# A change to a kernel

A Trainium2 kernel in raw Bass. Each change is traced through the code before it is run; then its result is given, and at the end why.

## The inputs

From the reference program:

~~~python
D_MODEL = 1024
BATCH = 1
SEQ = 512
DEPTH = 2
HEAD_DIM = 64
A_WIDTH = D_MODEL // 2
A_HEADS = A_WIDTH // HEAD_DIM
CHUNK = 128
B_WIDTH = D_MODEL // 2
CONV_WIDTH = 31
IN_WIDTH = 2 * A_WIDTH + 2 * B_WIDTH
ATTN_HEADS = D_MODEL // HEAD_DIM
DILATED_PATTERNS = ((128, 1), (512, 4), (2048, 16))
BLOCK = 128
ROPE_THETA = 10000.0
D_FF = 2816
FFN_CONV_WIDTH = 3
EPS = 1e-6
NEG = -1e30
NSA_Q_HEADS = 6
NSA_KV_HEADS = 2
NSA_HPG = NSA_Q_HEADS // NSA_KV_HEADS
NSA_WIDTH = NSA_Q_HEADS * HEAD_DIM
N_BRANCH = 3
NSA_KV_COLS = N_BRANCH * 2 * NSA_KV_HEADS * HEAD_DIM
CMP_BLOCK = 32
CMP_STRIDE = 16
CMP_HIDDEN = 64
SEL_BLOCK = 64
SEL_TOP_N = 16
WINDOW = 512
FORCE_SCORE = 1.0e4
GLA_HEADS = 6
GLA_DK = 32
GLA_DV = 64
GLA_WIDTH = GLA_HEADS * GLA_DV
GLA_GATE_RANK = 16
GLA_GATE_NORM = 16.0
GLA_CHUNK = 64
POOL_WINDOWS = (2, 4, 8, 16)
POOL_GROUPS = 4
POOL_GROUP = 64
POOL_WIDTH = POOL_GROUPS * POOL_GROUP
MIX_WIDTH = NSA_WIDTH + GLA_WIDTH + POOL_WIDTH
D_FF_2 = 4 * D_MODEL
def setup_inputs(seed=0):
    out = dict(first_inputs(seed))
    for name, value in second_inputs(seed + 1).items():
        if name != "x":
            out[name + "_2"] = value
    return out
def setup_inputs(seed=0):
    import zlib
    import numpy as np
    out = dict(_drawn_inputs(seed))
    spreads = {}
    factors = {'even_norm_g': 2.928,
     'even_b_in': 2.966,
     'even_v_ln_g': 8.0,
     'even_v_ln_b': 8.0,
     'even_b_s': 5.792,
     'even_conv_ln_g': 4.707,
     'even_conv_ln_b': 5.315,
     'odd_norm_g': 8.0,
     'ffn_norm_g': 2.909,
     'ffn_conv_b': 2.888,
     'cmp_pos_2': 22.687,
     'gla_b_gate_2': 8.0,
     'gla_norm_g_2': 23.32,
     'pool_scale_2': 22.406,
     'cmp_w1_2': 2.687}
    for name, (base, spread) in spreads.items():
        noise = np.random.default_rng([zlib.crc32(name.encode()), seed]).standard_normal(out[name].shape)
        drawn = base * np.exp(spread * noise) if base else spread * noise
        out[name] = jnp.asarray(drawn.astype(out[name].dtype))
    for name, factor in factors.items():
        out[name] = (out[name] * factor).astype(out[name].dtype)
    return out
~~~

## The kernel

This version passes the check below. Parts that the changes do not touch are left out, as marked.

~~~python
from contextlib import ExitStack
import numpy as np
import concourse.bass as bass
from concourse import mybir
F32 = mybir.dt.float32
F32R = mybir.dt.float32r
I32 = mybir.dt.int32
ALU = mybir.AluOpType
ACT = mybir.ActivationFunctionType
AX = mybir.AxisListType
P = 128
T = 512
TT = T // P
D = 1024
DC = D // P
# ... lines 16 to 30 left out
HD = 64
PAIRS = D // P
NSA_PAIRS = 3
# ... lines 34 to 58 left out
O_QKV = F_DOWN[0] + FC
O_OUT = O_QKV + 3 * PAIRS
F_UP[1] = O_OUT + DC
# ... lines 62 to 66 left out
OUTS = {"even": (E_OUT, 4, 4), "f0": (F_DOWN[0], 0, FC), "odd": (O_OUT, 0, PAIRS), "f1": (F_DOWN[1], 0, FC)}
# ... lines 68 to 93 left out
TABLES = [("identity", P), ("ones", P), ("eps", 2), ("pick", TT), ("swap2", P), ("cumulate", P), ("head_mean", P),
# ... lines 95 to 107 left out
UNIT0 = [PAIRS, PAIRS + 2 * NSA_PAIRS]
# ... lines 109 to 131 left out
def make_tables():
    t = {}
    i = np.arange(P)
    t["identity"] = np.eye(P)
# ... lines 136 to 140 left out
    for base in (0, HD):
# ... lines 142 to 166 left out
    last = CMP_STRIDE * np.arange(N_CMP)[None, None, :] + CMP_BLOCK - 1
# ... lines 168 to 176 left out
def program(nc, wstream, xt, vecs, tables, spatial_w, spatial_b, gate_w, pool_w, cmp_w1, cmp_w2, cmp_p, out):
    with ExitStack() as ctx:
# ... lines 179 to 182 left out
        PS = ctx.enter_context(nc.psum_tensor("PS", [P, 8, T], F32))
# ... lines 184 to 198 left out
        def tab(name):
            at, w = TAB_AT[name]
            return TAB[:, at:at + w]
# ... lines 202 to 225 left out
        with ExitStack() as odd:
# ... lines 227 to 229 left out
            OH = sb("OH", [P, PAIRS, T], F32R, scope=odd)
            OL = sb("OL", [P, PAIRS, T], F32R, scope=odd)
            VRAW = sb("VRAW", [P, T], scope=odd)
            QR = sb("QR", [P, T], scope=odd)
            KR = sb("KR", [P, T], scope=odd)
# ... lines 235 to 238 left out
            VT = sb("VT", [P, TT, P], scope=odd)
# ... lines 240 to 353 left out
        o_v = sem("o_v")
        o_cos = sem("o_cos")
# ... lines 356 to 358 left out
        o_turn = sem("o_turn")
        o_vt = sem("o_vt")
        o_hi = sem("o_hi")
        o_lo = sem("o_lo")
# ... lines 363 to 365 left out
        at_p = sem("at_p")
# ... lines 367 to 467 left out
        def _(pool):
# ... lines 469 to 477 left out
            def fold(dst, src, last, ready, at):
                for n in range(1, last + 1):
                    pool.wait_ge(ready, at + n + 1)
                    ins = pool.tensor_tensor(dst, src[:, 0, :] if n == 1 else dst, src[:, n, :], ALU.add)
                    if n < last:
                        pool.drain()
# ... lines 484 to 493 left out
            for l in range(DEPTH2):
# ... lines 495 to 502 left out
                for n in range(2):
                    pool.wait_ge(z_kept, Z_TILES * l + Z_PU[n] + 1)
                    if n:
                        pool.drain()
                    src, width = PU[:, n, :], 1
                    for dst in (PA, PD) if n == 0 else (PA, PD, PA, PD):
                        first = 2 * width - 1
                        pool.tensor_tensor(dst[:, first:], src[:, first:], src[:, first - width:POOL_PAD + T - width], ALU.add)
                        pool.drain()
                        src, width = dst, 2 * width
                    for half, win in ((0, PA), (1, PD)):
                        rows = slice(half * HD, (half + 1) * HD)
                        early = tab("inv_count")[rows, n * POOL_PAD:(n + 1) * POOL_PAD]
                        pool.tensor_tensor(win[rows, 0:POOL_PAD], win[rows, POOL_PAD:2 * POOL_PAD], early, ALU.mult)
                        pool.drain()
                        pool.tensor_scalar(win[rows, 2 * POOL_PAD:], win[rows, 2 * POOL_PAD:],
                                           tab("inv_window")[rows, n:n + 1], None, ALU.mult)
                        pool.drain()
# ... lines 521 to 529 left out
        def _(act):
            def split_hi(i, c, first=False):
                b = c % 2
                act.wait_ge(w_loaded[b], 16 * (i + c // 2 + 1))
                if not first:
                    act.wait_ge(tile_done, 2 * i + c - 1)
                act.activation(WH[:, b, :], RAW[:, b, :], ACT.Copy).then_inc(w_hi, 1)
# ... lines 537 to 540 left out
            def bring_root(nm):
                n = NORM[nm][1]
                act.activation(WARM[:, n:n + 1], tab("ones")[:, 0:1], ACT.Sqrt)
            def root(nm, bank, width):
                n = NORM[nm][1]
                eps = tab("eps")[:, 1:2] if nm.startswith("ln") else tab("eps")[:, 0:1]
# ... lines 547 to 549 left out
            def rows_hi(buf, base):
                for n in range(DC):
                    act.wait_ge(n_row, base + n + 1)
                    act.activation(HH[:, n, :], buf[:, n, :], ACT.Copy).then_inc(h_hi, 1)
# ... lines 554 to 564 left out
            split_hi(0, 0, first=True)
# ... lines 566 to 568 left out
            split_hi(0, 1, first=True)
            root("even", 2, D)
            def products(first, last):
                for k in range(first, last):
# ... lines 573 to 576 left out
                    else:
                        if k > RING:
                            act.wait_ge(e_tap, k - RING)
                        ins = act.activation(Y[:, RING_AT + k % RING, :], src, ACT.Copy, scale=w)
                    ins.then_inc(e_prod, 1)
            for j in range(HC):
                split_hi(0, 2 * j + 2)
                split_hi(0, 2 * j + 3)
                for k in range(j * DIAG // HC, (j + 1) * DIAG // HC):
                    ins = act.activation(TAPD[:, k, :], tab("identity"), ACT.Identity,
# ... lines 587 to 600 left out
            def y_high(n):
                act.wait_ge(e_y, n + 1)
                act.activation(HH[:, n, :], Y[:, n, :], ACT.Copy).then_inc(h_hi, 1)
            for j in range(HC):
                s = 2 * HC + j
                split_hi(0, s + 2)
# ... lines 607 to 611 left out
            split_hi(0, 14)
# ... lines 613 to 619 left out
            split_hi(0, 15)
# ... lines 621 to 623 left out
            split_hi(0, 16)
            gelu(14)
            products(28, TAPS)
            for t in range(TT):
                act.wait_ge(e_vt, t + 1)
                act.activation(VTOK[:, t, :], PS[:, TURN_BANK[t], :], ACT.Copy).then_inc(e_vtok, 1)
            split_hi(0, 17)
# ... lines 631 to 638 left out
            act.activation(RSTDV[:], PS[:, 7, :], ACT.Copy).then_inc(e_wide, 1)
            y_high(3)
            for n in range(HC):
                if n % 2 == 0:
                    split_hi(0, E_OUT + 2 + n // 2)
# ... lines 644 to 646 left out
                act.drain()
                act.activation(HH[:, HC + n, :], Y[:, HC + n, :], ACT.Copy).then_inc(h_hi, 1)
            split_hi(0, E_OUT + 4)
            act.wait_ge(r_loaded, 32)
            bring_root("f0")
            for j in range(4):
                split_hi(0, E_OUT + 5 + j)
# ... lines 654 to 661 left out
            def conv_ffn(l):
                base = F_UP[l] // 2
                cv = f"ffn_conv{l}"
                split_hi(base, 1)
# ... lines 666 to 675 left out
                def high(i):
                    act.wait_ge(f_mid, FC * l + i + 1)
                    act.activation(MH[:, bass.ds(i, 1), :], MID[:], ACT.Copy).then_inc(f_mhi, 1)
                split_hi(base, 2)
                last_tap(0, 0, first=True)
                split_hi(base, 3)
                last_tap(0, 1)
                gate(0)
                with act.Fori(1, FC) as i:
                    split_hi(base + i, 2)
                    last_tap(i, 0)
                    high(i - 1)
                    split_hi(base + i, 3)
# ... lines 689 to 693 left out
                for j in range(FC):
                    if j:
                        split_hi(0, F_DOWN[l] + j + 1)
# ... lines 697 to 710 left out
            def keep_pt(u, PT=PT):
                for part in range(2):
                    for e in range(2):
                        act.wait_ge(at_pt, 4 * u + 2 * part + e + 1)
                        act.activation(PT[:, e, TURNED_SBUF[part]], head_banks(e)[:, TURNED_PSUM[part]], ACT.Copy)\
                           .then_inc(at_ptc, 1)
            def moves(side, m, c):
                act.wait_ge(tile_done, O_QKV + 6 * m + c + 1)
                for head in range(0, P, HD):
                    for to, at in ((head, head + HD // 2), (head + HD // 2, head)):
                        ins = act.activation(RT[to:to + HD // 2, side, :], PS[at:at + HD // 2, c % 2, :], ACT.Copy)
                ins.then_inc(o_raw, 1)
            def keep_vt(j):
                act.wait_ge(o_turn, j + 1)
                act.activation(VT[:].rearrange("p (a b) c -> p a (b c)", a=2), PS[:, 4:8:3, T // 2:], ACT.Copy).then_inc(o_vt, 1)
            def high_q(j):
                act.wait_ge(o_rope, 2 * j + 2)
                for e in range(2):
                    own = slice(e * HD, (e + 1) * HD)
                    ins = act.activation(QS[own, e, :], QR[own, :], ACT.Copy, scale=-SCORE_SCALE)
                ins.then_inc(o_high, 1)
            def high_k(j):
                act.wait_ge(o_rope, 2 * j + 1)
                for e in range(2):
                    own, other = slice(e * HD, (e + 1) * HD), slice((1 - e) * HD, (2 - e) * HD)
                    act.activation(KS[own, e, :], KR[own, :], ACT.Copy)
                    ins = act.activation(KS[other, e, :], KR[own, :], ACT.Copy)
                ins.then_inc(o_high, 1)
            def heads_out(j):
                act.wait_ge(at_o, j + 1)
                act.activation(OH[:, bass.ds(j, 1), :], PS[:, 2, :], ACT.Copy).then_inc(o_hi, 1)
            base = O_QKV // 2
            split_hi(base, 1)
# ... lines 744 to 751 stand in the diff
            def pair_step(m, r, last=False):
                j = 2 * m + r
                c = 3 * r + 4
                moves(0, m, c - 1)
                exps(j)
                keep_vt(j)
                split_hi(base + 3 * m, c + 1)
                keep_pt(j)
                split_hi(base + 3 * m, c + 2)
                moves(1, m, c)
                if not last:
                    split_hi(base + 3 * m, c + 3)
                high_k(j + 1)
                high_q(j + 1)
                heads_out(j)
                if last:
                    split_hi(base + 3 * m, c + 3)
            with act.Fori(0, PAIRS // 2 - 1) as m:
                for r in range(2):
# ... lines 771 to 784 stand in the diff
            conv_ffn(1)
            split_hi(0, L_IN[0] + 1)
            root("final", 2, D)
            rows_hi(X, ROWS["final"])
            def layer_norm(nm, fill):
                bring_root(nm)
                squares(NB2, X, range(DC), n_cent, CENT[nm])
                root(nm, 3, D)
                bias = nm.replace("_", "_b")
                for n in range(DC):
                    act.wait_ge(n_row, ROWS[nm] + n + 1)
                    if fill is not None:
                        act.activation(HH[:, n, :], NB2[:, n, :], ACT.Identity, bias=vec(bias, n)).then_inc(h_hi, 1)
                    act.activation(X[:, n, :], NB2[:, n, :], ACT.Identity, bias=vec(bias, n)).then_inc(x_new, 1)
            def mix_layer(l):
                z0 = L_IN[l]
                def high_queries(jj):
                    act.wait_ge(r_done, 6 * l + 3 + jj)
                    act.wait_ge(*((g_ms, 3 * l + 1), (g_at, 3 * l + 3), (g_o, 3 * l + 3))[jj])
                    act.wait_ge(*((g_at, 3 * l + 2), (g_o, 3 * l + 2), (g_o, 3 * l + 3))[jj])
                    for e in range(2):
                        own = slice(e * HD, (e + 1) * HD)
                        ins = act.activation(ZS[own, Z_QS[jj][e], :], ZT[own, Z_Q[jj], :], ACT.Copy)
                    ins.then_inc(k_high, 1)
                def high_keys(b):
                    act.wait_ge(r_done, 6 * l + (2, 6)[b])
                    if b:
                        act.wait_ge(g_o, 3 * l + 3)
                    for e in range(2):
                        own = slice(e * HD, (e + 1) * HD)
                        ins = act.activation(keys_high(b, e, own), ZT[own, Z_KL[b], :], ACT.Copy)
                    ins.then_inc(k_own, 1)
                    act.wait_ge(k_own, 2 * l + b + 1)
                    for e in range(2):
                        own, other = slice(e * HD, (e + 1) * HD), slice((1 - e) * HD, (2 - e) * HD)
                        ins = act.activation(keys_high(b, e, other), keys_high(b, e, own).bitcast(F32), ACT.Copy)
                    ins.then_inc(k_high, 1)
                def hi(s):
                    split_hi(0, z0 + s)
                def take(s):
                    act.wait_ge(tile_done, z0 + s + 1)
                    ps = PS[:, z_bank(s), :]
                    if s == Z_GATE:
                        ins = act.activation(ZT[:, s, :], ps, ACT.Identity, bias=tab("bias_row"))
                    elif s in Z_PU:
                        act.wait_ge(m_zero, l + 1)
                        ins = act.activation(PU[:, Z_PU.index(s), POOL_PAD:], ps, ACT.Copy)
                    else:
                        ins = act.activation(ZT[:, s, :], ps, ACT.Copy, scale=-SCORE_SCALE if s in Z_Q else 1.0)
                    ins.then_inc(z_kept, 1)
                def gate_logs():
# ... lines 836 to 838 left out
                    act.drain()
                    act.activation(LS[:], LS[:], ACT.Exp, scale=-1.0)
                    act.drain()
# ... lines 842 to 846 left out
                def growth():
                    act.wait_ge(g_cum, l + 1)
                    act.activation(BC[:], PS[0:GK, 4:6, :], ACT.Copy, scale=1.0 / 16)
                    act.drain()
# ... lines 851 to 863 left out
                def keep_values(b):
                    act.wait_ge(v_turn, 2 * l + b + 1)
                    act.activation(VTS[:, b, :, :], PS[:, (3, 1)[b], :].rearrange("p (a b) -> p a b", a=TT), ACT.Copy)\
                       .then_inc(v_kept, 1)
                def keep_compressed():
                    act.wait_ge(c_kv, l + 1)
                    act.activation(KCS[:], PS[:, 5, 0:N_CMP], ACT.Copy)
                    act.wait_ge(m_zero, l + 1)
                    for i in range(TT):
                        ins = act.activation(VCS[CMP_ROW * i:CMP_ROW * i + N_CMP, i, :], PS[0:N_CMP, 6, 0:P], ACT.Copy)
# ... lines 874 to 877 left out
                def cmp_keep(jj):
                    act.wait_ge(c_t, NSA_PAIRS * l + jj + 1)
                    act.activation(PTC, PS[:, turned_bank(jj), 0:2 * P].rearrange("p (e t) -> p e t", e=2), ACT.Copy)\
# ... lines 881 to 885 left out
                def keep_gla_keys():
                    act.wait_ge(g_kt, l + 1)
                    view = KTOK[:].rearrange("p (a b) c -> p a (b c)", a=2)
                    act.activation(view[:, 0, :], PS[:, 4, 0:4 * GK], ACT.Copy)
                    act.activation(view[:, 1, :], PS[:, 7, 0:4 * GK], ACT.Copy).then_inc(g_ktok, 1)
                def keep_gla_values():
                    act.wait_ge(g_vt, l + 1)
                    for n in range(3):
                        ins = act.activation(GVTOK[:, :, n * P:(n + 1) * P],
                                             PS[:, 2 + n, :].rearrange("p (a b) -> p a b", a=TT), ACT.Copy)
                    ins.then_inc(g_vtok, 1)
                def gla_out(n):
                    act.wait_ge(g_o, 3 * l + n + 1)
                    act.activation(ZT[:, Z_GV + n, :], PS[:, 7, :], ACT.Copy)
                    act.activation(ZT[:, SQ[n], :], PS[:, 7, :], ACT.Square).then_inc(g_ok, 1)
                def gla_root(n):
                    act.wait_ge(g_ms, 3 * l + n + 1)
                    act.wait_ge(g_ki, l + 1)
                    act.activation(SD[n], PS[:, 4, :], ACT.Sqrt, bias=tab("eps")[:, 0:1]).then_inc(g_sd, 1)
                def bring_exp():
                    act.activation(WARM[:, 0:1], tab("ones")[:, 0:1], ACT.Exp)
# ... lines 907 to 909 left out
                def mix_high(c):
# ... lines 911 to 918 left out
                    act.activation(HH[:, c, :], mixed(c), ACT.Copy).then_inc(h_hi, 1)
# ... lines 920 to 1010 left out
            def square_ffn(l):
                for half in range(2):
                    up = L_IN[l] + Z_TILES + DC + half * 2 * F2H
                    done = F2C * l + F2H * half
                    with act.Fori(0, F2H // 2) as i:
                        for b in range(2):
                            act.wait_ge(tile_done, up + 2 * i + b + 1)
                            act.activation(RB[:, b, :], PS[:, b, :], ACT.Relu).then_inc(q_relu, 1)
                            split_hi(up // 2 + i, b + 2)
                            act.wait_ge(q_sq, done + 2 * i + b + 1)
                            act.activation(MH2[:, bass.ds(2 * i + b, 1), :], SB[:, b, :], ACT.Copy).then_inc(q_hi, 1)
                    last = l == DEPTH2 - 1 and half == 1
                    with act.Fori(1, F2H // 2 + (0 if last else 1)) as i:
                        for b in range(2):
                            split_hi((up + F2H) // 2 + i, b)
# ... lines 1026 to 1031 left out
        def _(pe):
            def project(i, c, bank=None):
                b = c % 2
                bank = b if bank is None else bank
                pe.wait_ge(w_lo, 2 * i + c + 1)
                for k in range(DC):
                    w = slice(k * P, (k + 1) * P)
                    pe.matmul(PS[:, bank, :], WH[:, b, w], HH[:, k, :], start=(k == 0), stop=False)
                    pe.matmul(PS[:, bank, :], WH[:, b, w], HL[:, k, :], start=False, stop=False)
                    last = pe.matmul(PS[:, bank, :], WL[:, b, w], HH[:, k, :], start=False, stop=(k == DC - 1))
                    if k == DC - 1:
                        last.then_inc(tile_done, 1)
# ... lines 1044 to 1056 left out
            def add_chunk(name, n, bank, high, low, ks=None):
                first, rows, count = OUTS[name]
                for k in range(count) if ks is None else ks:
                    slot, at = divmod(n * count + k, DC)
                    slot += first + rows
                    b, w = slot % 2, slice(at * P, (at + 1) * P)
                    pe.wait_ge(w_lo, slot + 1)
                    rh, rl = high[:, rows + k, :], low[:, rows + k, :]
                    pe.matmul(PS[:, bank, :], WH[:, b, w], rh, start=(rows + k == 0), stop=False)
                    pe.matmul(PS[:, bank, :], WH[:, b, w], rl, start=False, stop=False)
                    last = pe.matmul(PS[:, bank, :], WL[:, b, w], rh, start=False, stop=(k == count - 1))
                    if at == DC - 1:
                        last.then_inc(tile_done, 1)
                    elif k == count - 1:
                        last.then_inc(y_done, 1)
            def add_chunks(name, high, low, made, taken):
                for n in range(DC):
                    if n >= 4:
                        pe.wait_ge(x_ready, XR[taken] + n - 3)
                    if n == 0:
                        for k in range(OUTS[name][2]):
                            pe.wait_ge(made[0], made[1] + k + 1)
                            add_chunk(name, n, 4, high, low, (k,))
                    else:
                        add_chunk(name, n, 4 + n % 4, high, low)
            def sum_rows(buf, bank, waits, done):
                for q, (n, *wait) in enumerate(waits):
                    pe.wait_ge(*wait)
                    pe.matmul(PS[:, bank, :], tab("ones"), buf[:, n, :], start=(q == 0), stop=(q == len(waits) - 1))\
                      .then_inc(done, 1)
            def sum_squares(buf, n, bank, nm, final):
                pe.wait_ge(n_sq, NORM[nm][0] + n + 1)
                last = pe.matmul(PS[:, bank, :], tab("ones"), buf[:, n, :], start=(n == 0), stop=final)
                if final:
                    last.then_inc(n_sum, 1)
            def sum_folded(buf, nm):
                pe.wait_ge(n_part, PART[nm])
                pe.matmul(PS[:, 2, :], tab("ones"), buf[:, 0, :], start=True, stop=True).then_inc(n_sum, 1)
            def sum_last(bank, folded, buf, ready, at, nm, done):
                pe.wait_ge(n_part, PART[nm])
                pe.matmul(PS[:, bank, :], tab("ones"), folded, start=True, stop=False)
                pe.wait_ge(ready, at + DC)
                pe.matmul(PS[:, bank, :], tab("ones"), buf[:, DC - 1, :], start=False, stop=True).then_inc(done, 1)
            def sum_quarters(src, bank, ready, first, final):
                pe.wait_ge(*ready)
                for q in range(TT):
                    last = pe.matmul(PS[q * QUARTER:(q + 1) * QUARTER, bank, 0:P], tab("ones")[:, 0:QUARTER],
# ... lines 1104 to 1106 left out
            def widen(nm, bank):
                pe.wait_ge(n_inv, WIDE[nm])
                for q in range(TT):
                    pick = tab("pick")[:, q:q + 1].to_broadcast([P, P])
# ... lines 1111 to 1134 left out
            def tile(s):
                if s >= 2:
                    pe.wait_ge(e_z, s - 1)
                project(0, s)
# ... lines 1139 to 1159 left out
            for t in range(TT):
                for n in range(HC):
                    pe.wait_ge(e_vaff, n + 1)
                    last = pe.transpose(PS[:, TURN_BANK[t], n * P:(n + 1) * P], V[:, n, t * P:(t + 1) * P], tab("identity"))
# ... lines 1164 to 1182 left out
            for n in range(DC):
                if n == 0:
                    for k in range(4):
                        pe.wait_ge(h_lo, H_FILL["even_out"] + 4 + k + 1)
                        add_chunk("even", n, n, HH, HL, (k,))
                else:
                    add_chunk("even", n, n, HH, HL)
            def conv_ffn(l):
# ... lines 1191 to 1193 left out
                project(base, 1)
                with pe.Fori(1, FC) as i:
                    for b in range(2):
                        pe.wait_ge(f_z, 2 * FC * l + 2 * i + b - 1)
                        project(base + i, b)
# ... lines 1199 to 1214 left out
            def turn_p(u, PB=PB):
                for part, rows in enumerate(((2, 3), (0, 1))):
                    for e in range(2):
                        pe.wait_ge(at_p, 4 * u + 2 * part + e + 1)
                        for k, at in TURNED[part].items():
                            for i in rows:
                                if i >= k:
                                    last = pe.transpose(head_banks(e)[:, at:at + P],
                                                        PB[:, e, ROW_AT[i] + k * P:ROW_AT[i] + (k + 1) * P], tab("identity"))
                                    at += P
                        last.then_inc(at_pt, 1)
            def values(u, vt, PT=PT, bank=2):
                for part, rows in enumerate(((2, 3), (0, 1))):
                    pe.wait_ge(at_ptc, 4 * u + 2 * part + 2)
                    for k in TURNED[part]:
                        at = TURNED[part][k] - TURNED_PSUM[part].start + TURNED_SBUF[part].start
                        cols = slice(max(k, rows[0]) * P, (rows[1] + 1) * P)
                        for e in range(2):
                            last = pe.matmul(PS[e * HD:(e + 1) * HD, bank, cols], vt[:, k, e * HD:(e + 1) * HD],
                                             PT[:, e, at:at + cols.stop - cols.start], start=(part == 0 and k == 0),
                                             stop=(part == 1 and k == 1))
                last.then_inc(at_o, 1)
            base = O_QKV // 2
            def turn_v(j):
                pe.wait_ge(o_v, j + 1)
                for t in range(TT):
                    last = pe.transpose(PS[:, 4 + 3 * (t // 2), T // 2 + (t % 2) * P:T // 2 + (t % 2 + 1) * P],
                                        VRAW[:, t * P:(t + 1) * P], tab("identity"))
                last.then_inc(o_turn, 1)
            def pair_scores(j):
                def short(out, e, qs, ks, start):
                    own = slice(e * HD, (e + 1) * HD)
                    pe.matmul(out, QS[own, e, qs], KL[own, ks], start=start, stop=False)
                def full(out, e, qs, ks, stop):
                    return pe.matmul(out, QS[:, e, qs], KS[:, e, ks], start=False, stop=stop)
                pe.wait_ge(o_low, 2 * j + 2)
                scores(short, full, {})
# ... lines 1252 to 1259 stand in the diff
            pair_scores(0)
            def pair_step(m, r, last=False):
                j = 2 * m + r
                c = 3 * r + 4
                pe.wait_ge(o_v, j + 1)
                project(base + 3 * m, c)
                pe.wait_ge(o_vt, j + 1)
                turn_p(j)
                pe.wait_ge(o_cos, 2 * j + 3)
                project(base + 3 * m, c + 1)
                values(j, VT)
# ... lines 1271 to 1297 stand in the diff
            sum_quarters(NBF[:, 0, :], 2, (n_part, PART["final"]), True, False)
            sum_quarters(NBF[:, DC - 1, :], 2, (n_sq, NORM["final"][0] + DC), False, True)
            widen("final", 3)
            def layer_norm(nm):
                sum_last(0, MU[:], X, x_ready, XR[nm], nm, n_add)
                for n in range(DC):
                    sum_quarters(NB2[:, n, :], 3, (n_sq, NORM[nm][0] + n + 1), n == 0, n == DC - 1)
                widen(nm, 2)
            def mix_layer(l):
                z0 = L_IN[l]
                def tile(s):
                    if s >= 2:
                        kept(s - 1 if s >= Z_OG else s - 2)
                    if s in (Z_Q[2], Z_KW, Z_VW):
                        pe.wait_ge(r_done, 6 * l + 4 + s - Z_Q[2])
                    project(0, z0 + s, z_bank(s))
                def kept(s):
                    pe.wait_ge(z_kept, Z_TILES * l + s + 1)
                def gate_logits():
                    kept(Z_GATE)
                    for t in range(TT):
                        last = pe.transpose(PS[:, 6, t * P:(t + 1) * P], ZT[:, Z_GATE, t * P:(t + 1) * P], tab("identity"))
                    last.then_inc(g_gate, 1)
                    pe.wait_ge(m_loaded, M_LOADS * (l + 1))
                    for t in range(TT):
                        last = pe.matmul(PS[:, 2 + t // 2, (t % 2) * 2 * GK:(t % 2 + 1) * 2 * GK],
                                         ZT[0:RANK + 1, Z_GATE, t * P:(t + 1) * P], GW[:], start=True, stop=True)
                    last.then_inc(g_logit, 1)
                def cumulate():
                    pe.wait_ge(g_ls, l + 1)
                    for a in range(2):
                        for t in range(TT):
                            last = pe.matmul(PS[0:GK, 4 + a, t * P:(t + 1) * P], LS[:, t, a * GK:(a + 1) * GK], tab("cumulate"),
                                             start=True, stop=True)
                    last.then_inc(g_cum, 1)
                def swap(q):
# ... lines 1334 to 1336 left out
                    pe.matmul(PS[:, SWAPS[q][1], :], tab("swap2"), ZT[:, SWAPS[q][0], :], start=True, stop=True)\
# ... lines 1338 to 1346 left out
                def turn_values(b):
                    kept((Z_VS, Z_VW)[b])
                    for t in range(TT):
                        last = pe.transpose(PS[:, (3, 1)[b], t * P:(t + 1) * P], ZT[:, (Z_VS, Z_VW)[b], t * P:(t + 1) * P],
                                            tab("identity"))
# ... lines 1352 to 1371 left out
                def cmp_turn(jj):
                    pe.wait_ge(c_p, NSA_PAIRS * l + jj + 1)
                    for e in range(2):
                        last = pe.transpose(PS[:, turned_bank(jj), e * P:(e + 1) * P],
                                            PCB[:, e * TT:(e + 1) * TT, :].rearrange("p i n -> p (i n)"), tab("identity"))
# ... lines 1377 to 1401 left out
                def turn_gla_keys():
# ... lines 1403 to 1405 left out
                    for t in range(TT):
                        for a in range(2):
                            at = (t % 2) * 2 * GK + a * GK
                            last = pe.transpose(PS[:, 4 if t < 2 else 7, at:at + GK], GB[:, a, t * P:(t + 1) * P],
                                                tab("identity")[0:GK, 0:GK])
                    last.then_inc(g_kt, 1)
                def turn_gla_values():
# ... lines 1413 to 1415 left out
                    for n in range(3):
                        for t in range(TT):
                            last = pe.transpose(PS[:, 2 + n, t * P:(t + 1) * P], ZT[:, Z_GV + n, t * P:(t + 1) * P],
                                                tab("identity"))
# ... lines 1420 to 1465 left out
                def gla_squares(n):
# ... lines 1467 to 1469 left out
                    pe.matmul(PS[:, 4, :], tab("head_mean"), ZT[:, SQ[n], :], start=True, stop=True).then_inc(g_ms, 1)
# ... lines 1471 to 1558 left out
                for n in range(DC):
                    add_chunk(f"mix{l}", n, n, HH, HL)
            def square_ffn(l):
                for half in range(2):
                    up = L_IN[l] + Z_TILES + DC + half * 2 * F2H
                    done = F2C * l + F2H * half
                    if half:
                        for b in range(2):
                            pe.wait_ge(q_relu, done + b - 1)
                            project(up // 2, b)
                    else:
                        first_tiles(up // 2, H_FILL[f"up{l}"], 2)
                    with pe.Fori(1, F2H // 2) as i:
                        for b in range(2):
                            pe.wait_ge(q_relu, done + 2 * i + b - 1)
                            project(up // 2 + i, b)
# ... lines 1575 to 1581 left out
        def _(dve):
            def split_lo(i, c):
                b = c % 2
                dve.wait_ge(w_hi, 2 * i + c + 1)
                dve.tensor_tensor(WL[:, b, :], RAW[:, b, :], WH[:, b, :].bitcast(F32), ALU.subtract).then_inc(w_lo, 1)
# ... lines 1587 to 1591 left out
            def spread(nm, rstd=RSTD):
                dve.wait_ge(n_std, NORM[nm][1] + 1)
                dve.reciprocal(rstd[:], STD[:])
                dve.drain()
# ... lines 1596 to 1615 left out
            def add_chunk(name, n, scale=None):
                whole, count = CHUNK[name, n]
                dve.wait_ge(tile_done if whole else y_done, count)
                if scale is None:
                    ins = dve.tensor_tensor(X[:, n, :], X[:, n, :], PS[:, BANKS[name][n], :], ALU.add)
                else:
                    ins = dve.scalar_tensor_tensor(X[:, n, :], X[:, n, :], scale, PS[:, BANKS[name][n], :], ALU.mult, ALU.add)
                ins.then_inc(x_ready, 1)
            split_lo(0, 0)
# ... lines 1625 to 1627 left out
            split_lo(0, 1)
# ... lines 1629 to 1666 left out
            def step(s):
                normed(s)
                split_lo(0, s + 2)
            def mix_y(n):
# ... lines 1671 to 1674 left out
                dve.drain()
# ... lines 1676 to 1721 left out
            for n in range(HC):
                if n % 2 == 0:
                    split_lo(0, E_OUT + 2 + n // 2)
                low(Y, HC + n, H_FILL["even_out"])
            split_lo(0, E_OUT + 4)
            dve.wait_ge(r_loaded, 32)
            for j in range(4):
                split_lo(0, E_OUT + 5 + j)
                for n in ends("even", j):
                    add_chunk("even", n)
# ... lines 1732 to 1735 left out
            def conv_ffn(l):
                base = F_UP[l] // 2
                cv = f"ffn_conv{l}"
                split_lo(base, 1)
# ... lines 1740 to 1745 left out
                def taps(i, b):
                    w = VEC[:, bass.ds(VEC_AT[cv] + 8 * i + 4 * b, 4)]
                    dve.wait_ge(f_acc, 2 * FC * l + 2 * i + b + 1)
                    for back in (1, 2):
                        acc = ACCS[:, b, back:T]
                        ins = dve.scalar_tensor_tensor(acc, ZF[:, b, 0:T - back], w[:, 2 - back:3 - back], acc, ALU.mult, ALU.add)
                        if back == 1:
                            dve.drain()
# ... lines 1754 to 1764 left out
                for b in range(2):
                    normed(0, b, first=True)
                    split_lo(base, b + 2)
                    taps(0, b)
                def pair(i, first=False):
                    normed(i, 0)
                    split_lo(base + i, 2)
# ... lines 1772 to 1774 left out
                    split_lo(base + i, 3)
# ... lines 1776 to 1782 left out
                for j in range(FC):
                    if j:
                        split_lo(0, F_DOWN[l] + j + 1)
                    for n in ends(f"f{l}", j):
                        add_chunk(f"f{l}", n)
# ... lines 1788 to 1790 left out
            def maxima(u, mask, PB=PB, NEGMAX=NEGMAX, SUM=SUM):
                for q, i in enumerate(ROW_ORDER):
                    for e in range(2):
# ... lines 1794 to 1798 left out
                        dve.tensor_tensor_reduce(PB[:, e, row], head_banks(e)[:, row], tab(mask)[:, T - w:T], 1.0, 3.0e38,
                                                 ALU.add, ALU.min, NEGMAX[:, 4 * e + i:4 * e + i + 1]).then_inc(at_max, 1)
            def divide(u, gates=None, PB=PB, SUM=SUM, RCP=RCP):
                for part, rows in enumerate((slice(2, 4), slice(0, 2))):
# ... lines 1803 to 1805 left out
                    dve.drain()
                    if gates is not None:
                        dve.tensor_tensor(share, share, gates(rows), ALU.mult)
                        dve.drain()
# ... lines 1810 to 1815 left out
            def rope(dst, side, j, c):
                rope_cos(dst, side, j, c)
                rope_sin(dst, side)
            def rope_cos(dst, side, j, c):
                dve.wait_ge(o_raw, 2 * j + side + 1)
                dve.tensor_tensor(dst, PS[:, c % 2, :], COSR, ALU.mult).then_inc(o_cos, 1)
            def rope_sin(dst, side):
                dve.tensor_tensor(RT[:, side, :], RT[:, side, :], SINR, ALU.mult)
                dve.drain()
                dve.tensor_tensor(dst, dst, RT[:, side, :], ALU.add).then_inc(o_rope, 1)
            def low_q(j):
                dve.wait_ge(o_high, 2 * j + 2)
                for e in range(2):
                    own, other = slice(e * HD, (e + 1) * HD), slice((1 - e) * HD, (2 - e) * HD)
                    ins = dve.scalar_tensor_tensor(QS[other, e, :], QR[own, :], -SCORE_SCALE, QS[own, e, :].bitcast(F32),
                                                   ALU.mult, ALU.subtract)
                ins.then_inc(o_low, 1)
            def low_k(j):
                dve.wait_ge(o_high, 2 * j + 1)
                for e in range(2):
                    own = slice(e * HD, (e + 1) * HD)
                    ins = dve.tensor_tensor(KL[own, :], KR[own, :], KS[own, e, :].bitcast(F32), ALU.subtract)
                ins.then_inc(o_low, 1)
            def normed_v(m, c, b):
                dve.wait_ge(tile_done, O_QKV + 6 * m + c + 1)
                dve.tensor_tensor(VRAW[:], PS[:, b, :], RSTD[:], ALU.mult).then_inc(o_v, 1)
            def heads_low(j):
                dve.wait_ge(o_hi, j + 1)
                dve.tensor_tensor(OL[:, bass.ds(j, 1), :], PS[:, 2, :], OH[:, bass.ds(j, 1), :].bitcast(F32), ALU.subtract)\
                   .then_inc(o_lo, 1)
            split_lo(base, 1)
# ... lines 1847 to 1860 stand in the diff
                c = 3 * r + 4
                maxima(j, "dilated")
                rope_cos(KR[:], 0, j + 1, c - 1)
                divide(j)
                split_lo(base + 3 * m, c + 1)
                rope_sin(KR[:], 0)
                split_lo(base + 3 * m, c + 2)
# ... lines 1868 to 1879 stand in the diff
                    pair_step(m, r)
            pair_step(PAIRS // 2 - 1, 0, True)
            maxima(PAIRS - 1, "dilated")
# ... lines 1883 to 1891 stand in the diff
            spread_wide("final")
            rows(X, X, "final_norm_g", H_FILL["in0"])
            def layer_norm(nm, fill, slot=None):
                dve.wait_ge(n_add, ADD[nm])
                for n in range(DC):
                    dve.scalar_tensor_tensor(X[:, n, :], PS[:, 0, :], -1.0 / D, X[:, n, :], ALU.mult, ALU.add).then_inc(n_cent, 1)
                if slot:
                    split_lo(0, slot)
                spread_wide(nm)
                gain, bias = nm.replace("_", "_g"), nm.replace("_", "_b")
                for n in range(DC + 1):
                    if n < DC:
                        dve.scalar_tensor_tensor(NB2[:, n, :], X[:, n, :], vec(gain, n), PS[:, 2, :], ALU.mult, ALU.mult)\
                           .then_inc(n_row, 1)
                    if n and fill is not None:
                        dve.wait_ge(h_hi, fill + n)
                        dve.scalar_tensor_tensor(HL[:, n - 1, :], NB2[:, n - 1, :], vec(bias, n - 1), HH[:, n - 1, :].bitcast(F32),
                                                 ALU.add, ALU.subtract).then_inc(h_lo, 1)
            def mix_layer(l):
                z0 = L_IN[l]
                def lo(s):
                    split_lo(0, z0 + s)
                def kept(s):
                    dve.wait_ge(z_kept, Z_TILES * l + s + 1)
                def gate_logs():
                    dve.wait_ge(g_soft, l + 1)
                    ls = LS[:].rearrange("p (a b) c -> p a (b c)", a=2)
                    dve.scalar_tensor_tensor(ls, PS[:, 2:4, 0:4 * GK], 0.0, ls, ALU.min, ALU.subtract).then_inc(g_ls, 1)
                def chunked(x):
                    return x.rearrange("p a (c t) -> p a c t", t=GLA_CHUNK)
# ... lines 1922 to 1940 left out
                def turn(q):
                    dve.wait_ge(r_swap, 6 * l + q + 1)
                    z = ZT[:, SWAPS[q][0], :]
                    dve.tensor_tensor(z, z, tab("cos2"), ALU.mult)
                    dve.tensor_tensor(MU[:], PS[:, SWAPS[q][1], :], tab("sin2"), ALU.mult)
                    dve.drain()
                    dve.tensor_tensor(z, z, MU[:], ALU.add).then_inc(r_done, 1)
                    dve.drain()
# ... lines 1949 to 1976 left out
                def cmp_soft(jj):
# ... lines 1978 to 1981 left out
                    for e in range(2):
                        ins = dve.tensor_tensor(PC[:, e * TT:(e + 1) * TT, :],
                                                PS[:, (4, 7)[e], 0:TT * N_CMP].rearrange("p (i n) -> p i n", n=N_CMP),
                                                tab("cmp_mask").rearrange("p (i n) -> p i n", n=N_CMP), ALU.add)
                    ins.then_inc(c_sm, 1)
                    dve.drain()
                    dve.tensor_reduce(CM[:], PC, AX.X, ALU.min)
                    dve.drain()
                    dve.tensor_scalar(CM[:], CM[:], 1.0e20, None, ALU.min)
                    dve.drain()
# ... lines 1992 to 1995 left out
                def cmp_divide(jj):
# ... lines 1997 to 1999 left out
                    dve.drain()
                    dve.tensor_scalar(CS[:], CS[:], 1.0e-30, None, ALU.max)
                    dve.drain()
                    dve.reciprocal(CS[:], CS[:])
                    dve.drain()
# ... lines 2005 to 2007 left out
                    dve.drain()
                    share = CS[:].rearrange("p (q n) -> p q n", n=1).to_broadcast([P, 8, N_CMP])
                    dve.tensor_tensor(PC, PC, share, ALU.mult).then_inc(c_p, 1)
                def cmp_add(jj):
# ... lines 2012 to 2014 left out
                    dve.drain()
                def unit(k, slot=None):
# ... lines 2017 to 2020 left out
                    if slot:
                        lo(slot)
                def unit_add(k):
# ... lines 2024 to 2031 left out
                    dve.drain()
                def states():
                    dve.wait_ge(g_ds, l + 1)
                    for c in range(GLA_CHUNKS - 1):
# ... lines 2036 to 2042 left out
                        if c < GLA_CHUNKS - 2:
                            dve.drain()
                    ins.then_inc(g_st, 1)
                def mask_within(n):
# ... lines 2047 to 2050 left out
                    mask = tab("gla_mask").bitcast(I32).rearrange("p (a t) -> p a t", a=1).to_broadcast([P, TT, P])
# ... lines 2052 to 2055 left out
                def gla_scale(n):
                    o = ZT[:, Z_GV + n, :]
                    dve.scalar_tensor_tensor(o, o, vec(f"gla_norm_g{l}", n), RSTD[:], ALU.mult, ALU.mult)
                    dve.drain()
                def gla_invert(n):
                    dve.wait_ge(g_sd, 3 * l + n + 1)
                    dve.reciprocal(RSTD[:], SD[n])
                    dve.drain()
# ... lines 2064 to 2074 left out
                lo(2)
                lo(3)
                lo(4)
# ... lines 2078 to 2080 left out
                lo(5)
                blocks(1)
                lo(6)
                from_end()
                lo(7)
                lo(8)
                decay_keys()
                lo(9)
                decay_queries()
                inverse_keys()
                lo(10)
                lo(11)
                pool_scale(0)
                pool_scale(1)
                lo(12)
                lo(13)
                mask_within(0)
                states()
                lo(14)
                mask_within(1)
                turn(1)
                lo(15)
# ... lines 2103 to 2105 left out
                lo(16)
                low_queries(0)
                turn(3)
                unit(0, 17)
                low_queries(1)
                turn(4)
                unit_add(0)
                cmp_soft(0)
                unit(1, 18)
                low_queries(2)
                cmp_divide(0)
                turn(5)
                unit_add(1)
                cmp_soft(1)
                unit(2, 19)
                low_keys(1)
                cmp_divide(1)
                cmp_add(0)
                unit_add(2)
                cmp_soft(2)
                unit(3, 20)
                cmp_divide(2)
                cmp_add(1)
                unit_add(3)
                unit(4, 21)
                unit_add(4)
                unit(5, 22)
                mix_low(0)
                cmp_add(2)
                unit_add(5)
                for c in range(1, 4):
                    mix_low(c)
# ... lines 2138 to 2145 stand in the diff
                lo(Z_TILES + 5)
                for j in range(3):
                    lo(Z_TILES + 6 + j)
                    for n in ends(f"mix{l}", j):
                        add_chunk(f"mix{l}", n, ALPHA)
            def square_ffn(l):
                for half in range(2):
                    up = L_IN[l] + Z_TILES + DC + half * 2 * F2H
                    done = F2C * l + F2H * half
                    with dve.Fori(0, F2H // 2) as i:
                        for b in range(2):
                            dve.wait_ge(q_relu, done + 2 * i + b + 1)
                            dve.tensor_tensor(SB[:, b, :], RB[:, b, :], RB[:, b, :], ALU.mult).then_inc(q_sq, 1)
                            split_lo(up // 2 + i, b + 2)
                            dve.wait_ge(q_hi, done + 2 * i + b + 1)
                            dve.tensor_tensor(ML2[:, bass.ds(2 * i + b, 1), :], SB[:, b, :],
                                              MH2[:, bass.ds(2 * i + b, 1), :].bitcast(F32), ALU.subtract).then_inc(q_lo, 1)
                    last = l == DEPTH2 - 1 and half == 1
                    for j in range(F2H):
                        if j and not (last and j == F2H - 1):
                            split_lo(0, up + F2H + j + 1)
                        for n in ends(f"down{l}{half}", j):
                            add_chunk(f"down{l}{half}", n, None if half else ALPHA)
                    if not half:
                        split_lo(0, up + 2 * F2H + 1)
            for l in range(DEPTH2):
                mix_layer(l)
                layer_norm(f"ln1_{l}", H_FILL[f"up{l}"], L_IN[l] + Z_TILES + DC + 1)
                square_ffn(l)
                if l < DEPTH2 - 1:
# ... lines 2176 to 2187 left out
def lay_out(a):
# ... lines 2189 to 2194 left out
        both = np.stack([up[:, :FF].reshape(D, FC, P), up[:, FF:].reshape(D, FC, P)], 2).reshape(D, 2 * FF)
        return [_by_columns(both), _by_chunks(a["ffn_w_down"][l])]
    stream += ffn(0)
    qkv = a["odd_w_qkv"][0].reshape(D, 3, PAIRS, P)[:, [1, 0, 2]].transpose(0, 2, 1, 3).reshape(D, 3 * D)
    stream += [_by_columns(qkv), _by_chunks(a["odd_w_o"][0])]
    stream += ffn(1)
    for l in range(DEPTH2):
# ... lines 2202 to 2207 left out
        heads = q.reshape(D, 2, NSA_PAIRS, HD).transpose(0, 2, 1, 3).reshape(D, -1)
        threes = [np.concatenate([g[:, n * GK:(n + 1) * GK], none[:, :P - GK]], 1) for g in (gk, gq) for n in range(2)]
        head = [heads[:, n * P:(n + 1) * P] for n in range(NSA_PAIRS)]
# ... lines 2211 to 2263 left out
~~~

## The check

Each version is built for the chip and then run in the instruction-level simulator with its race detector on. The run must end, and the outputs must be finite and agree with the reference within bounds. A version can fail by a data race, a semaphore race, a deadlock, NaN or inf, wrong values, a read of memory that it has not written, or a refusal by the build. The simulator fills memory that was never written with NaN and refuses most reads of bytes that still belong to an earlier tile.

## Change 1, to the kernel above

~~~diff
--- before.py
+++ after.py
@@ -744,8 +744,8 @@
             moves(0, 0, 0)
             root("odd", 2, D)
             split_hi(base, 2)
+            split_hi(base, 3)
             moves(1, 0, 1)
-            split_hi(base, 3)
             high_k(0)
             high_q(0)
             split_hi(base, 4)
@@ -771,14 +771,13 @@
                     pair_step(m, r)
             pair_step(PAIRS // 2 - 1, 0, True)
             exps(PAIRS - 1)
-            act.wait_ge(o_turn, PAIRS)
-            act.activation(VT[:], PS[:, 1, :].rearrange("p (a b) -> p a b", a=TT), ACT.Copy).then_inc(o_vt, 1)
+            keep_vt(PAIRS - 1)
             keep_pt(PAIRS - 1)
             heads_out(PAIRS - 1)
             bring_root("f1")
             for n in range(DC):
-                if n:
-                    split_hi(0, O_OUT + n + 1)
+                if n < DC - 1:
+                    split_hi(0, O_OUT + n + 2)
                 new_x("f1", n)
                 high_scaled(n, "ffn_norm_g1")
                 square(NBF, n)
@@ -1252,8 +1251,7 @@
             first_tiles(base, H_FILL["odd"], 1)
             sum_folded(NBO, "odd")
             project(base, 1)
-            pe.wait_ge(o_cos, 1)
-            project(base, 2)
+            project(base, 2, 3)
             pe.wait_ge(o_cos, 2)
             project(base, 3)
             turn_v(0)
@@ -1271,27 +1269,26 @@
                 if not last:
                     pe.wait_ge(o_cos, 2 * j + 4)
                     project(base + 3 * m, c + 2)
-                    turn_v(j + 1)
+                turn_v(j + 1)
+                if last:
+                    pe.wait_ge(o_cos, 2 * PAIRS)
+                    pe.wait_ge(o_lo, PAIRS - 2)
+                    add_chunk("odd", 0, 0, OH, OL, range(0, 5))
                 pe.wait_ge(o_lo, j + 1)
                 pair_scores(j + 1)
             with pe.Fori(0, PAIRS // 2 - 1) as m:
                 for r in range(2):
                     pair_step(m, r)
             pair_step(PAIRS // 2 - 1, 0, True)
-            heads = range(PAIRS - 1)
-            pe.wait_ge(o_cos, 2 * PAIRS)
-            add_chunk("odd", 0, 0, OH, OL, heads)
-            pe.wait_ge(o_v, PAIRS)
-            for t in range(TT):
-                last = pe.transpose(PS[:, 1, t * P:(t + 1) * P], VRAW[:, t * P:(t + 1) * P], tab("identity"))
-            last.then_inc(o_turn, 1)
+            add_chunk("odd", 0, 0, OH, OL, (5, 6))
+            add_chunk("odd", 1, 1, OH, OL, range(0, 5))
+            pe.wait_ge(o_vt, PAIRS)
             turn_p(PAIRS - 1)
-            pe.wait_ge(o_vt, PAIRS)
             values(PAIRS - 1, VT)
-            add_chunk("odd", 1, 1, OH, OL, heads[:5])
+            add_chunk("odd", 1, 1, OH, OL, (5, 6))
             pe.wait_ge(o_lo, PAIRS)
             add_chunk("odd", 0, 0, OH, OL, (PAIRS - 1,))
-            add_chunk("odd", 1, 1, OH, OL, range(5, PAIRS))
+            add_chunk("odd", 1, 1, OH, OL, (PAIRS - 1,))
             for n, bank in zip(range(2, DC), (4, 5, 6, 7, 3, 2)):
                 add_chunk("odd", n, bank, OH, OL)
             conv_ffn(1)
@@ -1847,14 +1844,17 @@
             split_lo(base, 2)
             spread("odd")
             dve.tensor_tensor(COSR, tab("cos"), RSTD[:], ALU.mult)
+            dve.drain()
+            rope_cos(KR[:], 0, 0, 0)
+            rope_cos(QR[:], 1, 0, 1)
+            split_lo(base, 3)
             dve.tensor_tensor(SINR, tab("sin"), RSTD[:], ALU.mult)
             dve.drain()
-            rope(KR[:], 0, 0, 0)
-            rope(QR[:], 1, 0, 1)
-            split_lo(base, 3)
+            rope_sin(KR[:], 0)
+            rope_sin(QR[:], 1)
+            normed_v(0, 2, 3)
             low_k(0)
             low_q(0)
-            normed_v(0, 2, 0)
             split_lo(base, 4)
             def pair_step(m, r, last=False):
                 j = 2 * m + r
@@ -1868,12 +1868,11 @@
                 rope(QR[:], 1, j + 1, c)
                 if not last:
                     split_lo(base + 3 * m, c + 3)
-                    normed_v(m, c + 1, (c + 1) % 2)
+                normed_v(m, c + 1, (c + 1) % 2)
                 low_k(j + 1)
                 low_q(j + 1)
                 heads_low(j)
                 if last:
-                    normed_v(m, c + 1, (c + 1) % 2)
                     split_lo(base + 3 * m, c + 3)
             with dve.Fori(0, PAIRS // 2 - 1) as m:
                 for r in range(2):
@@ -1883,9 +1882,9 @@
             divide(PAIRS - 1)
             heads_low(PAIRS - 1)
             for n in range(DC):
-                if n:
-                    split_lo(0, O_OUT + n + 1)
                 add_chunk("odd", n)
+                if n < DC - 1:
+                    split_lo(0, O_OUT + n + 2)
                 low_scaled(n, "ffn_norm_g1", H_FILL["f1"])
             conv_ffn(1)
             split_lo(0, L_IN[0] + 1)
@@ -2138,8 +2137,8 @@
                 lo(23)
                 mix_low(4)
                 for n in range(3):
+                    lo(24 + n)
                     gla_invert(n)
-                    lo(24 + n)
                     gla_scale(n)
                     gla_gate(n)
                     mix_low(5 + n)
~~~

### Trace

1. The hunks, in order.
   - ACT prologue: `split_hi(base, 3)` moves ahead of `moves(1, 0, 1)`.
   - ACT tail: V of pair 7 is kept by `keep_vt(PAIRS - 1)` (banks 4 and 7) instead of from bank 1. The out-weight splits are `O_OUT + n + 2` for n < 7.
   - PE prologue: slot 2 goes to bank 3, and the `o_cos` 1 wait is gone.
   - PE last step and tail: `turn_v(7)` is unconditional, and chunks 0 and 1 (banks 0, 1) are split into pieces.
   - DVE prologue: cos before sin, and `normed_v(0, 2, 3)` before `low_k`.
   - DVE last step: `normed_v` comes earlier.
   - DVE tail: `split_lo` follows `add_chunk`.
   - DVE mix: `lo(24 + n)` precedes `gla_invert(n)`.

2. ACT prologue. `split_hi(base, 3)` waits `tile_done` >= O_QKV+2, the value `moves(1, 0, 1)` waits for. Tile 1 needs `w_lo` from `split_lo(base, 1)`, which DVE issues first. Nothing ACT now delays is needed for tile 1, so no cycle forms.

3. Slot 2 in bank 3: who else holds that bank? Slots 0 and 1 are in banks 0 and 1, and the folded sum is in bank 2. The f0 chunks use bank 4 and then 4+n%4. "even" chunk 3 used bank 3, but `add_chunks` of f0 follows that residual update long before. The inner lines of `conv_ffn` are left out, so their banks cannot be checked.
   The next writer is the scores. `pair_scores(0)` comes after `turn_v(0)` on PE, and `turn_v(0)` waits `o_v` >= 1, incremented by `normed_v(0, 2, 3)`, the sole reader of bank 3. The reuse is closed.

4. Does dropping `o_cos` 1 expose bank 0? Its next write is `project(base, 4)` in step 0, after `o_cos` >= 2. `rope_cos` waits for `o_raw`, so ACT's `moves` reads are finished too. Bank 1 is rewritten by slot 3 behind the same `o_cos` 2. Both close.

5. DVE prologue. COSR is written, `dve.drain()` follows, then both `rope_cos` read it. SINR is written and drained before `rope_sin`. KR and QR were written by cos before that drain. RT sides 0 and 1 were covered by `o_raw` 1 and 2. The Trainium skill warns that a same-engine read after write is unsafe without a wait; here each pair has a drain or a semaphore. `low_k` reads KR after `o_high` 1, which ACT gives after `o_rope` 1.
   Can it hang? `rope_cos(QR)` needs `o_raw` 2; ACT reaches it after `split_hi(base, 3)` and tile 1. `split_lo(base, 3)` needs that split. `normed_v` needs tile 2, whose `split_lo(base, 2)` is already issued. PE slot 3 needs `w_lo` 4 and `o_cos` 2, both before `normed_v`. All advance.

6. Middle trip, j = 2. The PE order still ends with values, the last project, `turn_v(3)`, `o_lo` wait, scores. DVE keeps its old order. The dedents alter nothing here.

7. Last step, m = 3, r = 0, j = 6, c = 4. Slot 22 (Q) goes to bank 0 and slot 23 (V) to bank 1. DVE `normed_v(3, 5, 1)` waits for tile 23. PE projects it after `o_cos` 15 and `o_vt` 7, neither of which needs `low_k(7)`.
   Does it overwrite VRAW too soon? Tile 23 follows `turn_v(6)` in PE order, and the Trainium skill states that PE matmuls complete in program order. Closed.

8. `turn_v(7)` writes the upper halves of banks 4 and 7. `keep_vt(6)` is behind `o_vt` 7. Both `keep_pt` parts are behind the `at_ptc` waits of `values(6)`. Scores 7 then leave those halves unread until `keep_vt(7)`, the same layout as in every loop trip; the PSUM page says `first_mm` clears bits, not data, so V survives. `keep_vt(7)` writes VT after `o_turn` 8, which follows `values(6)`, VT's last reader.

9. Chunk 0 early. `o_cos` 16 frees bank 0 from Q of pair 7. Heads 0 to 4 need `o_lo` 5, and the wait is 6. The weight is slot O_OUT (24 in this stream), from `split_lo(base + 9, 6)`, before `rope(QR)`. Heads 5 and 6 follow after `o_lo` >= 7. The k pieces are 0–4, 5–6, 7: start once at k=0, stop and `tile_done` at k=7.
   Chunk 1: bank 1 was read by `normed_v(7)`, covered by `o_v` 8 inside `turn_v(7)`. Its pieces are also 0–4, 5–6, 7. Its weight, slot 25, needs `split_hi(base + 9, 7)`, which waits for tile 23 and follows `heads_out(6)`. That needs `at_o` 7, already issued. No cycle.
   Bits: groups 0 and 1 are open in different banks while scores use other banks, so no `start` clears another group.

10. Tail. PE waits `o_vt` 8 before `turn_p(7)`. ACT reaches it through `exps(7)`, fed by scores 7 and `maxima(7)`, neither needing a later PE item. So ACT's read of banks 4 and 7 precedes the overwrite. `values(7)` still follows `o_vt` 8. Chunk 0 issues its final k before chunk 1's, so `tile_done` counts keep their order. Bank 2 is reused last, after `o_lo` 8.

11. Out-weight splits. The old n = 1..7 gave O_OUT+2..8; the new n = 0..6 gives O_OUT+2..8. At n=0 ACT waits `tile_done` O_OUT+1 (chunk 0), DVE adds chunk 0 and then splits slot +2, and PE can run chunk 2. At n=3 chunk 3's completion opens slot +5, while chunk 4 already has `w_lo` from n=2. At n=6 slot +8 needs chunk 6, split at n=4. At n=7 nothing is split. Counts match and no cycle arises.

12. Mix hunk. The ACT lines with `hi(24 + n)` are left out. `gla_invert(n)` contains a wait, a reciprocal and a drain, with no increment, so no engine could have depended on it to reach that split. Moving `lo` first adds no new dependency edge that could close a cycle. RSTD is now drained directly before `gla_scale`. `w_lo` may release PE earlier, but the reciprocal reads SD in ZT-side SBUF storage.

13. Correction to 12: SD's storage is not printed. It is written by ACT as `SD[n]`, and PE projections write only PSUM, so the earlier release cannot overwrite it directly.

14. Nothing followed leads to a failure. The riskiest new access is slot 2's projection into bank 3, closed toward the scores by `pe.wait_ge(o_v, j + 1)` in `turn_v(0)`. Next is `turn_v(7)` with `keep_vt(7)`, closed by `pe.wait_ge(o_vt, PAIRS)`. The forecast is a pass, with some doubt left for unprinted lines.

Verdict before the run: it passes the check (chance of passing: 88 in 100).

### Result

The version passed the check. It also gave the right result on a Trainium2 chip.

## Why change 1 passed

A near version failed with a data race:

~~~text
PsumBankConflict: PSUM bank conflict (core 0): PE WRITE(PS) and the earlier Activation READ(PS) both use PSUM bank 4, partitions 0-31, and nothing orders them: the earlier instruction is Activation instruction #574 and engine PE is only synchronized with Activation instructions through #573.
Prior Instruction I-1282 : ACT Activation wait:S[o_turn]>=8 out=[dt.float32@VT_set:[[512, 128], [1, 512]]] in=[dt.float32@PS_set+2304:[[4096, 128], [1536, 2], [1, 256]], 0, 1, 0] func=ActivationFunctionType.Copy  update:S[o_vt]++1
[cut]
~~~

From that version to this one:

~~~diff
--- before.py
+++ after.py
@@ -1283,6 +1283,6 @@
             add_chunk("odd", 0, 0, OH, OL, (5, 6))
             add_chunk("odd", 1, 1, OH, OL, range(0, 5))
+            pe.wait_ge(o_vt, PAIRS)
             turn_p(PAIRS - 1)
-            pe.wait_ge(o_vt, PAIRS)
             values(PAIRS - 1, VT)
             add_chunk("odd", 1, 1, OH, OL, (5, 6))
~~~

The easiest place to break is the move of the last V transposes from bank 1 into the upper halves of banks 4 and 7. `keep_vt(PAIRS - 1)` reads them through `PS[:, 4:8:3, T // 2:]`, and `turn_p(PAIRS - 1)` then transposes into `head_banks(e)`, whose definition is not printed. The message places that write in bank 4.

ACT reaches `keep_vt` only after `exps`. The near version's waits inside `turn_p`, on `at_p`, likely covered ACT only through `exps`, matching "synchronized with Activation instructions through #573". Its `pe.wait_ge(o_vt, PAIRS)` stood after `turn_p`, so #574 was unordered with the PE write. #574 is `keep_vt`: it waits `S[o_turn]>=8`, starts at element 2304 = 4·512 + 256 with bank step 1536 = 3·512, writes VT and increments `o_vt`.

Moving the wait before `turn_p` orders it. The message and the PSUM page agree on the rule: two engines in one bank and quadrant need an ordering.

In the original kernel the later wait was enough because V lay in bank 1: it had to protect VT for `values`, and ACT's read of bank 1 from `add_chunk("odd", 1, 1, ...)`, and both stood after it. The loop's `pair_step` already waits `o_vt` before `turn_p(j)`. Chunks 0 and 1 accumulate in banks 0 and 1, each with one `start` and one final k.

The trace in hindsight. Step 10 decided it: PE waits `o_vt` 8 before `turn_p(7)`, so ACT's read precedes the overwrite. Step 1 left the moved wait out of its list. The recounts hold: slots 22 to 25, `o_lo` 6 against a need of 5, and weight slots O_OUT+2 to +8 in both orders. Step 12's "ZT-side SBUF storage" was a guess with no printed support, withdrawn in step 13. Steps 3, 8, 10 and 12 lean on left-out lines (the `conv_ffn` banks, `scores` and `head_banks`, `exps`, the ACT side of the mix). The simulator pass settles those doubts for the checker, and the chip gave the right result.

To carry over. When a tail step moves data into a PSUM bank that later transposes reuse, check that the wait for the other engine's copy-out stands before the first of those transposes into that bank, not only before the use of the copied data.
